# A change to a kernel

A Trainium2 kernel in Tile for eight cores. Each change is traced through the code before it is run; then its result is given, and at the end why.

## The inputs

From the reference program:

~~~python
D_MODEL = 1024
BATCH = 1
SEQ = 512
DEPTH = 2
DEC_BATCH = 1
DEC_SEQ = 256
PAST_LEN = 128
HEAD_DIM = 64
A_WIDTH = D_MODEL // 2
A_HEADS = A_WIDTH // HEAD_DIM
B_WIDTH = D_MODEL - A_WIDTH
IN_AB = 3 * A_WIDTH + 3 * B_WIDTH
DILATED_BRANCHES = ((128, 1), (512, 4), (2048, 16))
CONV_WIDTH = 3
ROPE_THETA = 500000.0
ROPE_DIM = HEAD_DIM // 4
RWKV_HEAD = 64
RWKV_HEADS = D_MODEL // RWKV_HEAD
DECAY_LORA = 64
AAA_LORA = 64
GATE_LORA = 128
GN_EPS = 64e-5
N_MEM = 256
CA_HEADS = 4
CA_HEAD_DIM = D_MODEL // CA_HEADS
FF_RAW = -(-8 * D_MODEL // 3)
D_FF = -(-FF_RAW // 256) * 256
N_EVEN = (DEPTH + 1) // 2
N_ODD = DEPTH // 2
RMS_EPS = 1e-6
NEG_INF = -1e30
kernel_name = 'hybrid_dilated_conv_rwkv7_encoder'
~~~

The reference program's inputs, by name, type and shape, before any split over the cores:

~~~text
x_prompt: bfloat16 [1, 512, 1024]
x_sample: bfloat16 [1, 256, 1024]
mem_prompt: bfloat16 [1, 256, 1024]
mem_sample: bfloat16 [1, 256, 1024]
norm_mix: bfloat16 [2, 1024]
norm_cross: bfloat16 [2, 1024]
norm_mem: bfloat16 [2, 1024]
norm_ffn: bfloat16 [2, 1024]
norm_final: bfloat16 [1024]
ab_w_in: bfloat16 [1, 1024, 3072]
ab_w_out: bfloat16 [1, 1024, 1024]
ab_conv: bfloat16 [1, 3, 512]
rw_mu: bfloat16 [1, 6, 1024]
rw_wr: bfloat16 [1, 1024, 1024]
rw_wk: bfloat16 [1, 1024, 1024]
rw_wv: bfloat16 [1, 1024, 1024]
rw_wo: bfloat16 [1, 1024, 1024]
rw_w0: bfloat16 [1, 2, 1024]
rw_w1: bfloat16 [1, 2, 1024, 64]
rw_w2: bfloat16 [1, 2, 64, 1024]
rw_a0: bfloat16 [1, 2, 1024]
rw_a1: bfloat16 [1, 2, 1024, 64]
rw_a2: bfloat16 [1, 2, 64, 1024]
rw_g1: bfloat16 [1, 1024, 128]
rw_g2: bfloat16 [1, 128, 1024]
rw_kk: bfloat16 [1, 1024]
rw_ka: bfloat16 [1, 1024]
rw_rk: bfloat16 [1, 16, 64]
rw_lnx_w: bfloat16 [1, 1024]
rw_lnx_b: bfloat16 [1, 1024]
ca_wq: bfloat16 [2, 1024, 1024]
ca_wkv: bfloat16 [2, 1024, 2048]
ca_wo: bfloat16 [2, 1024, 1024]
ffn_wgu: bfloat16 [2, 1024, 5632]
ffn_wdown: bfloat16 [2, 2816, 1024]
~~~

## The kernel

This version passes the check below. Parts that the changes do not touch are left out, as marked.

~~~python
import numpy as np
import concourse.bass as bass
import concourse.tile as tile
from concourse import mybir
from concourse.kernels.custom_comms.mesh import (
    tile_mesh_allgather_device,
    tile_mesh_alltoall_device,
)
BF = mybir.dt.bfloat16
F32 = mybir.dt.float32
ACTF = mybir.ActivationFunctionType
ALU = mybir.AluOpType
# ... lines 13 to 60 left out
        self.tc, self.ins, self.stack = tc, ins, []
# ... lines 62 to 66 left out
class K:
    def __init__(self, tc, ins, outs):
        self.tc, self.ins, self.outs = tc, ins, outs
# ... lines 70 to 72 left out
        self.V, self.A, self.G, self.PE, self.SP = nc.vector, nc.scalar, nc.gpsimd, nc.tensor, nc.sync
# ... lines 74 to 78 left out
    def ps(self, name="ps", side=None):
        return self.bank([128, 512], F32, name, side)
# ... lines 81 to 83 left out
        ins = self.tc.keep_in_program_order(self.A.preload_act_table_set(name))
# ... lines 85 to 97 left out
        for dst, src in parts(t):
# ... lines 99 to 121 left out
    def rnorm(self, gcol, outs, after=None):
        V, A, PE, G = self.V, self.A, self.PE, self.G
# ... lines 124 to 126 left out
        sq = act.tile([128, 8, 96], BF, name="sq", tag="sq")
# ... lines 128 to 136 left out
        A.activation(out=r[:], in_=r[:], func=ACTF.Exp, scale=-0.5)
# ... lines 138 to 158 left out
        self.A.copy(out=hi, in_=src)
        self.V.tensor_tensor(out=lo, in0=src, in1=hi, op=ALU.subtract)
    def setup(self):
        tc, nc, ins = self.tc, self.nc, self.ins
        V, A, PE, G, SP = self.V, self.A, self.PE, self.G, self.SP
# ... lines 164 to 170 left out
        self.ident = c.tile([128, 128], BF, name="ident")
        G.dma_start(out=self.ident[:], in_=self.id_d[:, :])
# ... lines 173 to 182 left out
        G.dma_start(out=rows[32:40, :], in_=ins["norm_final"].rearrange("(k c) -> k c", c=128))
        G.dma_start(out=rows[40:88, :], in_=ins["rw_mu"].rearrange("o i (k c) -> (o i k) c", c=128))
        rows2 = c.tile([12, 128], BF, name="rows2")
        V.memset(rows2[:], 0.0)
        G.dma_start(out=rows2[9:12, 64:128], in_=ins["ab_conv"][0])
        G.dma_start(out=rows2[0:2, :], in_=ins["rw_w0"][0])
        G.dma_start(out=rows2[2:4, :], in_=ins["rw_a0"][0])
        for i, nm in enumerate(("rw_kk", "rw_ka")):
            G.dma_start(out=rows2[4 + i:5 + i, :], in_=ins[nm][:, :])
        G.dma_start(out=rows2[6:7, :], in_=ins["rw_rk"].rearrange("o h c -> o (h c)"))
# ... lines 193 to 197 left out
        self.chan = c.tile([128, 12], F32, name="chan")
        p = self.psb("prow")
        PE.transpose(p[:, 0:32], rowsA[:], self.ident[0:32, 0:32])
        V.tensor_scalar(out=self.gainsA[:], in0=p[:, 0:32], scalar1=32.0, scalar2=None, op0=ALU.mult)
# ... lines 202 to 209 left out
        self.V.tensor_copy(out=self.chan[:], in_=p[:, 96:108])
        self.V.tensor_scalar(out=self.gains[:, 0:40], in0=p[:, 0:40], scalar1=32.0, scalar2=None, op0=ALU.mult)
        self.V.tensor_copy(out=self.gains[:, 40:88], in_=p[:, 40:88])
    def load_tok(self, pool, srcs, name, tag):
        tiles = []
# ... lines 215 to 219 left out
    def feature_major(self, tiles, out_bf, stat, n):
        V, A, PE = self.V, self.A, self.PE
        T = n * 128
# ... lines 223 to 225 left out
        for k in range(8):
# ... lines 227 to 230 left out
            sq = self.s0.tile([128, T], BF, name="fsq", tag="fsq", bufs=2)
# ... lines 232 to 237 left out
        A.activation(out=stat[:, 0:T], in_=stat[:, 0:T], func=ACTF.Exp, scale=-0.5)
# ... lines 239 to 243 left out
    def stage0(self, send, kvs0):
        tc, nc, ins = self.tc, self.nc, self.ins
        V, A, PE, G, SP = self.V, self.A, self.PE, self.G, self.SP
# ... lines 247 to 254 left out
        SP.dma_start(out=own[0:64, :], in_=ins["x_prompt"][0][bass.ds(self.pid * 64, 64), :])
        SP.dma_start(out=own[64:96, :], in_=ins["x_sample"][0][bass.ds(self.pid * 32, 32), :])
        rope = s0.tile([16, 2, 768], F32, name="rope")
        SP.dma_start(out=rope[:], in_=self.rope_d[:, :, :])
        perm = s0.tile([16, 16], F32, name="perm")
        SP.dma_start(out=perm[:], in_=self.perm_d[:, :])
# ... lines 261 to 269 left out
        G.dma_start(out=bias[:].rearrange("p a b -> p (a b)"), in_=self.bias_d[:, :])
# ... lines 271 to 274 left out
        for _ in self.feature_major(xt, xT, rs, 6):
# ... lines 276 to 284 left out
        ks = s0.tile([128, 2, 768], BF, name="ks")
# ... lines 286 to 318 left out
        pv = self.psb("pv")
        for i in range(6):
            PE.transpose(pv[:, i * 64:(i + 1) * 64], vT[:, 128 * i:128 * i + 128], self.ident[0:64, 0:64])
        A.copy(out=vtok[:], in_=pv[:, 0:384].rearrange("p (i d) -> p i d", i=6))
# ... lines 323 to 330 left out
        def conv(o, L):
# ... lines 332 to 339 left out
            c0 = 64 if o else 0
# ... lines 341 to 343 left out
        for o, L in SEQS:
            conv(o, L)
        tiles = [(o, L, i) for o, L in SEQS for i in range(L // 128)]
        def scores(o, L, i):
            q0 = o + 128 * i
            p = self.ps("sc")
            b0 = 384 - 128 * i
# ... lines 351 to 366 left out
        for n_, (o, L, i) in enumerate(tiles):
# ... lines 368 to 383 left out
            if i == nt - 1:
                n = L // 8
                c0 = 64 if o else 0
# ... lines 387 to 389 left out
        for k in range(8):
            PE.transpose(po[:, k * 96:(k + 1) * 96], own[:, k * 128:(k + 1) * 128], self.ident[0:96, 0:96])
        V.tensor_copy(out=self.x[:], in_=po[:, 0:768].rearrange("p (k t) -> p k t", k=8))
        self.rcol = self.const.tile([128, 4], F32, name="rcol")
        p = self.ps("prc")
        for t in range(4):
            PE.matmul(p[:, t:t + 1], lhsT=self.rm[0:1, 128 * t:128 * t + 128], rhs=self.one1[0:1, 0:1], start=True, stop=True)
        V.tensor_copy(out=self.rcol[:], in_=p[:, 0:4])
        for _ in self.mem_kv(0, wmh, wm[0], kvs0, s0):
            pass
    def mem_kv(self, l, hi, lo, kv, pool, kf=None):
        V, A, PE = self.V, self.A, self.PE
        mT, rm, rcol = self.mT, self.rm, self.rcol
        p = self.ps("pk")
        i = 0
        for ww in (hi, lo):
# ... lines 406 to 408 left out
            yield
        kf = pool.tile([128, 512], F32, name="kf", tag="kf", bufs=1) if kf is None else kf
        V.tensor_tensor(out=kf[:, 0:512], in0=p[:], in1=rm[:], op=ALU.mult)
        self.split(kf[:, 0:512], kv[:, 0:512], kv[:, 512:1024])
        p = self.ps("pvv")
        wl = (hi, lo) if l == 0 else (hi,)
        n = 8 * len(wl)
        for t in range(4):
# ... lines 417 to 421 left out
            yield
        if l == 0:
            vf = pool.tile([128, 512], F32, name="vf", tag="vf", bufs=1)
# ... lines 425 to 430 left out
    def add_res(self, half, pv):
        s = slice(4 * half, 4 * half + 4)
        self.V.tensor_tensor(out=self.x[:, s, :], in0=pv, in1=self.x[:, s, :], op=ALU.add)
    def cross(self, l, kv):
        V, A, PE, G = self.V, self.A, self.PE, self.G
# ... lines 436 to 445 left out
        def ev(half, pv):
            s = slice(4 * half, 4 * half + 4)
            A.activation(out=qf[:, s, :], in_=pv, func=ACTF.Copy, scale=1.0 / 16)
            A.copy(out=qh[:, s, :], in_=qf[:, s, :])
# ... lines 450 to 453 left out
        for b in range(2):
            p = self.ps("csc")
# ... lines 456 to 474 left out
        for b in range(8):
            PE.transpose(pt[:, 96 * b:96 * b + 96], pr[:, b // 2, 128 * (b % 2):128 * (b % 2) + 128], self.ident[0:96, 0:96])
        pT = act.tile([128, 8, 96], BF, name="cpT", tag="sq")
        ptv = pt[:, 0:768].rearrange("p (b t) -> p b t", b=8)
        V.tensor_copy(out=pT[:, 0:4, :], in_=ptv[:, 0:4, :])
        A.copy(out=pT[:, 4:8, :], in_=ptv[:, 4:8, :])
# ... lines 481 to 483 left out
        for half in range(2):
            p = self.ps("cpo")
# ... lines 486 to 497 left out
            s = slice(4 * half, 4 * half + 4)
            A.copy(out=oh[:, s, :], in_=pv)
# ... lines 500 to 502 left out
    def ffn(self, l, extra, nx, mid=None):
        V, A, PE = self.V, self.A, self.PE
# ... lines 505 to 509 left out
        for j in range(11):
# ... lines 511 to 513 left out
            gu.append(parts)
        slots = list(extra) if isinstance(extra, (list, tuple)) else [extra] * nx
        gus = [self.wslot(gu[j], slots[j - 2] if 2 <= j < 2 + len(slots) else None) for j in range(11)]
        if mid is not None:
# ... lines 518 to 520 left out
        for j in range(11):
            wv = gus[j][:].rearrange("p (k n) -> p k n", k=8)
            p = self.ps("pgu")
# ... lines 524 to 527 left out
            th = act.tile([128, 2, 96], F32, name="th", tag="th", bufs=3)
            self.recent = [A.activation(out=th[:], in_=pv[:, 0:2, :], func=ACTF.Tanh, scale=0.5)]
            V.scalar_tensor_tensor(out=th[:], in0=th[:], scalar=1.0, in1=pv[:, 0:2, :], op0=ALU.add, op1=ALU.mult)
# ... lines 531 to 534 left out
        for s in range(6):
# ... lines 536 to 538 left out
            ds.append(self.wslot(parts))
        wf = lambda k, m: ds[k // 4][:, (k % 4) * 1024 + m * 128:(k % 4) * 1024 + m * 128 + 128]
        def ev(half, pv):
            s = slice(4 * half, 4 * half + 4)
            V.scalar_tensor_tensor(out=self.x[:, s, :], in0=pv, scalar=0.5, in1=self.x[:, s, :], op0=ALU.mult, op1=ALU.add)
        self.proj(wf, (hT,), 22, ev, "pdn")
    def final(self):
        V, A, PE, SP = self.V, self.A, self.PE, self.SP
# ... lines 547 to 550 left out
        for k in range(8):
            PE.transpose(p[0:96, 128 * k:128 * k + 128], y[:, k, :], self.ident[:])
        tok = act.tile([96, 1024], BF, name="tok")
        V.tensor_copy(out=tok[:, 0:512], in_=p[0:96, 0:512])
        A.copy(out=tok[:, 512:1024], in_=p[0:96, 512:1024])
        every = act.tile([96, 8, 1024], BF, name="every")
        tile_mesh_allgather_device(self.tc, every[:], tok[:], "R P F -> S P R F", replica_groups=GROUPS)
        SP.dma_start(out=self.outs[0][0].rearrange("(r t) d -> t r d", r=8), in_=every[0:64, :, :])
        SP.dma_start(out=self.outs[1][0].rearrange("(r t) d -> t r d", r=8), in_=every[64:96, :, :])
    def rwkv_tables(self):
        i = np.arange(128)
        same = (i[:, None] // 64) == (i[None, :] // 64)
        lt = (i[:, None] < i[None, :]) & same
        gt = (i[:, None] > i[None, :]) & same
# ... lines 565 to 567 left out
        mk = [np.concatenate([-f(s), f(s | eye), f(s | eye), -f(s.T & ~same16)], 1) for s in (lt, gt)]
# ... lines 569 to 573 left out
        ms = [-f(m.T) * m16 for m in (lt, gt)]
        tab = np.concatenate(mk + [blk, blk / 64] + ms + [m16, e16, e64, scan], 1)
        return np.ascontiguousarray(tab, np.float32)
    def rwkv_prep(self, pool):
        nc, ins = self.nc, self.ins
        V, A, PE, G, SP = self.V, self.A, self.PE, self.G, self.SP
        tab_d = nc.inline_tensor(self.rwkv_tables(), name="rw_tab")
        self.tab = pool.tile([128, 1152 + 512 + 80 + 780], BF, name="rwtab")
        G.dma_start(out=self.tab[:], in_=tab_d[:, :])
# ... lines 583 to 587 left out
        gm = self.g_mix[1].unsqueeze(1).to_broadcast([128, 6, 8])
        G.tensor_tensor(out=cf[:, 1], in0=muv, in1=gm, op=ALU.mult)
        G.tensor_tensor(out=cf[:, 0], in0=gm, in1=cf[:, 1], op=ALU.subtract)
        G.tensor_scalar(out=cf[:, 1], in0=cf[:, 1], scalar1=0.5, scalar2=None, op0=ALU.mult)
        self.Wctx = self.tc.sbuf_pool(name="rwW", bufs=1, side="right", reuse_waits="tile")
# ... lines 593 to 597 left out
        for g in (3, 4, 5, 1, 0, 2):
            for src, c0 in gsrc[g]:
                SP.dma_start(out=self.W[g][:, 1, :, c0:c0 + src.shape[1]], in_=src.rearrange("(k p) n -> p k n", p=128))
        for g in (3, 4, 5, 1, 0, 2):
            for j in range(2):
                G.tensor_tensor(out=self.W[g][:, j], in0=self.W[g][:, 1], in1=cf[:, j, (0, 2, 3, 1, 4, 5)[g], :].unsqueeze(2).to_broadcast([128, 8, 128]), op=ALU.mult)
        self.w2 = w2 = pool.tile([128, 5, 128], BF, name="w2")
        G.memset(w2[:], 0.0)
        for d in range(2):
            SP.dma_start(out=w2[64 * d:64 * d + 64, d, :], in_=ins["rw_w2"][0, d])
            SP.dma_start(out=w2[64 * d:64 * d + 64, 2 + d, :], in_=ins["rw_a2"][0, d])
        SP.dma_start(out=w2[:, 4, :], in_=ins["rw_g2"][0])
        self.wh1 = pool.tile([128, 8, 256], BF, name="wh1")
        self.hc = hc = pool.tile([128, 6], F32, name="hc")
        G.tensor_scalar(out=hc[:, 0:4], in0=self.chan[:, 0:4], scalar1=0.5, scalar2=None, op0=ALU.mult)
        G.tensor_scalar(out=hc[:, 4:5], in0=self.chan[:, 5:6], scalar1=0.5, scalar2=None, op0=ALU.mult)
        G.tensor_scalar(out=hc[:, 5:6], in0=self.chan[:, 5:6], scalar1=-0.5, scalar2=1.0, op0=ALU.mult, op1=ALU.add)
        self.gne = pool.tile([128, 1], F32, name="gne")
        G.memset(self.gne[:], 64e-5)
    def rwkv(self):
        tc, nc, ins = self.tc, self.nc, self.ins
        V, A, PE, G, SP = self.V, self.A, self.PE, self.G, self.SP
        CW = 0.5 * float(np.exp(-0.5))
        SEG = ((0, 512, 1), (512, 256, 515))
# ... lines 622 to 625 left out
        ms16 = lambda d: tab[:, 1280 + 128 * d:1408 + 128 * d]
# ... lines 627 to 629 left out
        U = lambda d, h, b: (d * 2 + h) * 6 + b
        with tc.sbuf_pool(name="rw", bufs=1, reuse_waits="tile") as rw:
            AR = rw.tile([128, 2, 6, 2, 128], BF, name="AR")
            BK = rw.tile([128, 2, 2, 768], BF, name="BK")
            Vt = rw.tile([128, 6, 128], BF, name="Vt")
# ... lines 635 to 639 left out
            ks = rw.tile([128, 768], BF, name="ks")
            A16 = rw.tile([128, 24, 128], BF, name="A16")
            X = rw.tile([128, 24, 16], BF, name="X")
            Bt = rw.tile([128, 2, 2, 6, 128], BF, name="Bt")
            ctx = tc.sbuf_pool(name="rwx", bufs=1, reuse_waits="tile")
            rx = ctx.__enter__()
            t = lambda nm, dt=BF, **kw: rx.tile([128, 768], dt, name=nm, **kw)
            rT, kT, vT, hw, ha = t("rT"), t("kT"), t("vT"), t("hw"), t("ha")
            with tc.sbuf_pool(name="rwa", bufs=1, reuse_waits="tile") as ra:
# ... lines 649 to 658 left out
                with tc.collective(replica_groups=GROUPS, shared_outs=[xall[:], pqall[:]], sems=2) as cc:
                    inc = cc.remote_dma_broadcast_einops(xall[:], mine[:].rearrange("p k t -> p (k t)"), remote_sem=cc.sems[0], repeat="R p f -> S p R f")
                    for g in range(3):
                        p = self.ps("pq")
# ... lines 663 to 665 left out
                        pqc = A.copy(out=pq[:, g], in_=p[:, 0:192].rearrange("p (j t) -> p j t", j=2))
                    inc2 = cc.remote_dma_broadcast_einops(pqall[:], pq[:].rearrange("p g j t -> p (g j t)"), remote_sem=cc.sems[1], repeat="R p f -> S p R f")
# ... lines 668 to 672 left out
                tha, (kk, kkr) = [[rt[:, o + 768 * d:o + 768 * d + 768] for d in range(2)] for o in (3120, 4656)]
                for d in range(2):
                    G.memset(th65[d][:, :, 0:1], 0.0)
                hs = ra.tile([128, 768], F32, name="hs")
# ... lines 677 to 682 left out
                for k in range(8):
                    V.tensor_copy(out=xo[:, k, 1:513].rearrange("p (r t) -> p r t", r=8), in_=xv[:, k, :, 0:64])
                    with tc.issue_after(pqc.ins):
                        A.copy(out=xo[:, k, 515:771].rearrange("p (r t) -> p r t", r=8), in_=xv[:, k, :, 64:96])
                    for o, L, b in SEG:
                        c0 = 64 if o else 0
                        (G if o else V).tensor_tensor(out=xv[:, k, :, c0:c0 + L // 8], in0=r8(xo[:, k, b - 1:b - 1 + L]), in1=r8(xo[:, k, b + 1:b + 1 + L]), op=ALU.add)
                def base(g, dst, seg=SEG):
                    for o, L, b in seg:
                        p = self.ps("rwb")
# ... lines 693 to 696 left out
                        A.copy(out=dst[:, o:o + L], in_=p[:, 0:L])
                base(1, kT)
                pv = pqall[:].rearrange("p r (g j t) -> p g j r t", g=3, j=2)
                tanhs = []
                for g, dst in ((0, hs), (1, ha), (2, hg)):
                    for o, L, b in SEG:
                        c0 = 64 if o else 0
                        n = L // 8
                        E = G if g == 2 else V
                        E.tensor_copy(out=r8(qo[:, g, b:b + L]), in_=pv[:, g, 1, :, c0:c0 + n])
                        E.tensor_tensor(out=r8(dst[:, o:o + L]), in0=r8(qo[:, g, b - 1:b - 1 + L]), in1=pv[:, g, 0, :, c0:c0 + n], op=ALU.add)
                        E.tensor_tensor(out=dst[:, o:o + L], in0=dst[:, o:o + L], in1=qo[:, g, b + 1:b + 1 + L], op=ALU.add)
                        if g == 0:
                            with ext:
                                tanhs.append(A.activation(out=hw[:, o:o + L], in_=hs[:, o:o + L], func=ACTF.Tanh))
                def hid(d):
                    for o, L, b in SEG:
                        s = slice(o, o + L)
                        p = self.ps("uw")
                        PE.matmul(p[:, 0:L], lhsT=w2[:, d, :], rhs=hw[:, s], start=True, stop=True)
                        with ext:
                            tanhs.append(A.activation(out=th65[d][:, o // 64:(o + L) // 64, 1:65], in_=p[:, 0:L].rearrange("p (c t) -> p c t", t=64), func=ACTF.Tanh, scale=0.5, bias=hc[:, d:d + 1]))
                        p = self.ps("ua")
                        PE.matmul(p[:, 0:L], lhsT=w2[:, 2 + d, :], rhs=ha[:, s], start=True, stop=True)
                        with ext:
                            tanhs.append(A.activation(out=tha[d][:, s], in_=p[:, 0:L], func=ACTF.Tanh, scale=0.5, bias=hc[:, 2 + d:3 + d]))
                hid(0)
                V.tensor_scalar(out=kkr[:], in0=kT[:], scalar1=self.chan[:, 4:5], scalar2=None, op0=ALU.mult)
                V.tensor_tensor(out=kk[:], in0=kkr[:], in1=kkr[:], op=ALU.mult)
                rn = pqall[:].rearrange("p r n -> p (r n)")[:, 0:1536].bitcast(F32)
                base(0, rT, SEG[0:1])
                for o, L, b in SEG:
                    s = slice(o, o + L)
                    p = self.ps("kn")
# ... lines 731 to 737 stand in the diff
                with lnt:
                    A.activation(out=rn, in_=rn, func=ACTF.Ln)
                    A.activation(out=rn, in_=rn, func=ACTF.Exp, scale=-0.5)
                V.tensor_tensor(out=kk[:], in0=kkr[:], in1=rn, op=ALU.mult)
                base(0, rT, SEG[1:2])
                kd = [kkr, kd1]
                def elem(d):
                    z = th65[d]
                    V.tensor_scalar(out=z[:, :, 1:65], in0=z[:, :, 1:65], scalar1=1.0, scalar2=None, op0=ALU.add)
                    V.tensor_tensor_scan(th[d], scan, th[d], 0.0, ALU.mult, ALU.add)
                    with lnt:
                        A.activation(out=Ec[:, d, :].unsqueeze(2), in_=z[:, :, 64:65], func=ACTF.Exp, scale=-CW)
                    inc, exc = z[:, :, 1:65], z[:, :, 0:64]
                    if d:
                        V.tensor_copy(out=tot[:].unsqueeze(2), in_=z[:, :, 64:65])
                        V.tensor_tensor(out=z, in0=tot[:].unsqueeze(2).to_broadcast([128, 12, 65]), in1=z, op=ALU.subtract)
                        inc, exc = exc, inc
                    at, rt_, bh, kh = AR[:, d, :, 0, :], AR[:, d, :, 1, :], BK[:, d, 0, :], BK[:, d, 1, :]
                    bc2 = lambda a: a.rearrange("p (b c) t -> p b c t", c=2)
                    bt = lambda a: a.rearrange("p b (c t) -> p b c t", c=2)
                    with lnt:
                        A.activation(out=c12(bh), in_=inc, func=ACTF.Exp, scale=CW)
                    with lnt:
                        A.activation(out=bt(rt_), in_=bc2(inc), func=ACTF.Exp, scale=-CW)
                    with lnt:
                        A.activation(out=bt(at), in_=bc2(exc), func=ACTF.Exp, scale=-CW)
                    V.tensor_scalar(out=kd[d][:], in0=tha[d][:], scalar1=hc[:, 4:5], scalar2=hc[:, 5:6], op0=ALU.mult, op1=ALU.add)
# ... lines 765 to 771 stand in the diff
                    V.tensor_tensor(out=rt_, in0=b6(rT[:]), in1=rt_, op=ALU.mult)
                elem(0)
# ... lines 774 to 785 stand in the diff
                    for b in bs:
                        u = U(d, h, b)
                        hs = slice(64 * h, 64 * h + 64)
                        ts = slice(128 * b, 128 * b + 128)
                        p = self.ps("amat", d)
                        PE.matmul(p[:, 0:256], lhsT=BK[hs, d, 1, ts], rhs=AR[hs, d, b, :, :].rearrange("p a t -> p (a t)"), start=True, stop=True)
                        PE.matmul(p[:, 256:384], lhsT=BK[hs, d, 0, ts], rhs=AR[hs, d, b, 1, :], start=True, stop=True)
                        PE.matmul(p[:, 384:512], lhsT=AR[hs, d, b, 0, :], rhs=BK[hs, d, 0, ts], start=True, stop=True)
                        A.copy(out=M[:, u, 256:512], in_=p[:, 256:512])
                        V.tensor_tensor(out=M[:, u, 0:256], in0=p[:, 0:256], in1=mk(d)[:, 0:256], op=ALU.mult)
                def apost(d, h):
                    us = slice(U(d, h, 0), U(d, h, 0) + 6)
                    bc = lambda m: m.unsqueeze(1).to_broadcast([128, 6, 128])
                    V.tensor_tensor(out=A16[:, us, :], in0=M[:, us, 384:512], in1=bc(ms16(d)), op=ALU.mult)
                    G.tensor_copy(out=X[:, us, :], in_=e16.unsqueeze(1).to_broadcast([128, 6, 16]))
                    G.tensor_tensor(out=M[:, us, 384:512], in0=M[:, us, 384:512], in1=bc(mk(d)[:, 384:512]), op=ALU.mult)
                    G.tensor_tensor(out=M[:, us, 256:384], in0=M[:, us, 256:384], in1=bc(mk(d)[:, 256:384]), op=ALU.mult)
                def tok(d):
                    for i, src in enumerate((lambda b: AR[:, d, b, 0, :], lambda b: BK[:, d, 0, 128 * b:128 * b + 128], lambda b: BK[:, d, 1, 128 * b:128 * b + 128])):
                        p = self.psb("tok", d)
                        for b in range(6):
                            PE.transpose(p[:, 128 * b:128 * b + 128], src(b), self.ident[:])
                        pv = p[:, 0:768].rearrange("p (b n) -> p b n", b=6)
                        if i == 0:
                            for h in range(2):
                                A.activation(out=R[:, U(d, h, 0):U(d, h, 0) + 6, 0:64], in_=pv[:, :, 64 * h:64 * h + 64], func=ACTF.Copy, scale=-1.0)
                        else:
                            A.copy(out=Bt[:, d, i - 1], in_=pv)
                def akv(d):
                    for h in range(2):
                        p = self.ps("akv", d)
                        for b in range(6):
# ... lines 818 to 836 stand in the diff
                p = self.psb("vt")
                for b in range(6):
                    PE.transpose(p[:, 128 * b:128 * b + 128], vT[:, 128 * b:128 * b + 128], self.ident[:])
                A.copy(out=Vt[:], in_=p[:, 0:768].rearrange("p (b n) -> p b n", b=6))
                kf = re_.tile([128, 512], F32, name="kf1")
                mem = self.mem_kv(1, self.wh1, self.wkv1, self.kvs1, None, kf)
                for h in range(2):
                    for b in range(6):
                        amat(1, h, (b,))
                        horner(0)
                        next(mem, None)
# ... lines 848 to 858 stand in the diff
                    PE.matmul(p[:, 0:L], lhsT=blk, rhs=ks[:, s], start=True, stop=True)
                    V.tensor_tensor(out=bonus[:, s], in0=p[:, 0:L], in1=vT[:, s], op=ALU.mult)
            ctx.__exit__(None, None, None)
            with tc.sbuf_pool(name="rwm", bufs=1, reuse_waits="tile") as rm:
                Ya = rm.tile([128, 24, 128], BF, name="Ya")
                GI = rm.tile([128, 2, 12, 128], BF, name="GI")
                EN = rm.tile([128, 2, 12, 64], BF, name="EN")
                S = rm.tile([128, 2, 12, 64], BF, name="S")
                QT = rm.tile([128, 2, 6, 128], BF, name="QT")
                G.memset(GI[:], 0.0)
                DT = lambda u: M[:, u, 0:128]
                KT = lambda u: M[:, u, 384:512]
                def solve(d):
                    for q in range(4 * d, 4 * d + 4):
                        qs = slice(3 * q, 3 * q + 3)
                        (V if q % 2 else G).tensor_tensor(out=M[:, qs, 0:128].rearrange("p u (q j) -> p u q j", j=16),
                                        in0=X[:, qs, :].unsqueeze(2).to_broadcast([128, 3, 8, 16]),
                                        in1=m16.rearrange("p (q j) -> p q j", j=16).unsqueeze(1).to_broadcast([128, 3, 8, 16]), op=ALU.mult)
                    for q in range(3 * d, 3 * d + 3):
                        p = self.ps("kt", d)
                        pv = p[:].rearrange("p (u t) -> p u t", u=4)
                        for i in range(4):
                            PE.matmul(pv[:, i, :], lhsT=M[:, 4 * q + i, 384:512], rhs=DT(4 * q + i), start=True, stop=True)
                        A.copy(out=M[:, 4 * q:4 * q + 4, 384:512], in_=pv)
                def siter(d, it):
                    for q in range(3 * d, 3 * d + 3):
                        p = self.ps("yy", d)
                        pv = p[:].rearrange("p (u t) -> p u t", u=4)
                        for i in range(4):
                            u = 4 * q + i
                            PE.matmul(pv[:, i, :], lhsT=DT(u), rhs=R[:, u, :], start=True, stop=(it == 0))
                            if it:
                                PE.matmul(pv[:, i, :], lhsT=KT(u), rhs=Ya[:, u, :], start=False, stop=True)
                        if (q + it) % 2:
                            A.copy(out=Ya[:, 4 * q:4 * q + 4, :], in_=pv)
                        else:
                            V.tensor_copy(out=Ya[:, 4 * q:4 * q + 4, :], in_=pv)
                def trans(d):
                    for b0, nb in ((0, 4), (4, 2)):
                        for c in range(2):
                            cs = slice(64 * c, 64 * c + 64)
                            p = self.ps("gn", d)
                            pv = p[:].rearrange("p (b n) -> p b n", b=4)
                            for bi in range(nb):
                                b = b0 + bi
                                for h in range(2):
                                    hs = slice(64 * h, 64 * h + 64)
                                    u = U(d, h, b)
                                    PE.matmul(pv[hs, bi, 0:64], lhsT=Ya[cs, u, 0:64], rhs=Bt[cs, d, 0, b, hs], start=True, stop=True)
                                    PE.matmul(pv[hs, bi, 64:128], lhsT=Bt[cs, d, 0, b, hs], rhs=Ya[cs, u, 64:128], start=True, stop=False)
                                    PE.matmul(pv[hs, bi, 64:128], lhsT=Bt[cs, d, 1, b, hs], rhs=Vt[cs, b, hs], start=False, stop=True)
                            sel = lambda ap: ap.rearrange("p (b c) n -> p b c n", c=2)[:, b0:b0 + nb, c, :]
                            for h in range(2):
                                hs = slice(64 * h, 64 * h + 64)
                                V.tensor_tensor(out=sel(GI[hs, d])[:, :, hs], in0=pv[hs, 0:nb, 0:64],
                                                in1=e64[hs].unsqueeze(1).to_broadcast([64, nb, 64]), op=ALU.add)
                            V.tensor_tensor(out=sel(EN[:, d]), in0=pv[:, 0:nb, 64:128],
                                            in1=sel(Ec[:, d].unsqueeze(2)).to_broadcast([128, nb, 64]), op=ALU.mult)
                def qt(d):
                    for b0, nb in ((0, 4), (4, 2)):
                        p = self.ps("qt", d)
                        pv = p[:].rearrange("p (b n) -> p b n", b=4)
                        for bi in range(nb):
                            for h in range(2):
                                u = U(d, h, b0 + bi)
                                PE.matmul(pv[64 * h:64 * h + 64, bi, :], lhsT=Ya[:, u, 0:64], rhs=M[:, u, 256:384], start=True, stop=True)
                        V.tensor_tensor(out=QT[:, d, b0:b0 + nb, :], in0=pv[:, 0:nb, :], in1=AR[:, d, b0:b0 + nb, 1, :], op=ALU.add)
                chains = []
                for d in range(2):
                    for c0, n in ((0, 8), (8, 4)):
# ... lines 929 to 936 stand in the diff
                            a, nx = o[step], o[step + 1]
                            if step == 0:
                                G.tensor_copy(out=S[:, d, nx, :], in_=EN[:, d, a, :])
                                continue
                            p = self.ps("ch", d)
# ... lines 942 to 965 stand in the diff
                rs = rm.tile([128, 768], F32, name="grs")
                gt = rm.tile([128, 768], BF, name="gt")
                sd = rm.tile([128, 8, 96], BF, name="rsend")
                for o, L, b in SEG:
                    s = slice(o, o + L)
                    p = self.ps("gate")
                    PE.matmul(p[:, 0:L], lhsT=w2[:, 4, :], rhs=hg[:, s], start=True, stop=True)
# ... lines 973 to 980 stand in the diff
                    A.activation(out=ysq[:, s], in_=yc[:, s], func=ACTF.Square)
                    p = self.ps("var")
                    PE.matmul(p[:, 0:L], lhsT=blkm, rhs=ysq[:, s], start=True, stop=True)
                    with glt:
                        A.activation(out=rs[:, s], in_=p[:, 0:L], func=ACTF.Ln, bias=self.gne[:])
# ... lines 986 to 1014 stand in the diff
                rv = self.const.tile([128, 8, 96], BF, name="rrecv")
                tile_mesh_alltoall_device(tc, rv[:], sd[:], replica_groups=GROUPS)
# ... lines 1017 to 1027 stand in the diff
            kvs0 = p0.tile([128, 2048], BF, name="kvs0")
            sh = p0.tile([128, 8, 192], BF, name="send")
            recv = p0.tile([128, 8, 192], BF, name="recv")
            big = p0.tile([128, 20480], BF, name="big")
            self.big = big
            with tc.sbuf_pool(name="s0", bufs=1) as s0:
                self.s0 = s0
                xp, xs = self.ins["x_prompt"][0], self.ins["x_sample"][0]
                self.xt = []
                for i, src in enumerate([xp[128 * i:128 * i + 128, :] for i in range(4)] + [xs[128 * i:128 * i + 128, :] for i in range(2)]):
                    self.SP.dma_start(out=big[:, 1024 * i:1024 * i + 1024], in_=src)
                    self.xt.append(big[:, 1024 * i:1024 * i + 1024])
# ... lines 1040 to 1043 left out
            self.kvctx = tc.sbuf_pool(name="kvp0", bufs=1, side="right", reuse_waits="tile")
            kv0 = self.kvctx.__enter__().tile([128, 8, 2048], BF, name="kv0")
            tile_mesh_allgather_device(tc, kv0[:], kvs0[:], "R P F -> S P R F", replica_groups=GROUPS)
            with tc.sbuf_pool(name="act0", bufs=1, reuse_waits="tile") as self.act:
                self.layer0_rest(kv0, recv, [big[:, 4096 * i:4096 * i + 4096] for i in range(5)])
    def layer0_rest(self, kv0, recv, wts0):
        wab = self.ins["ab_w_out"][0]
        slots = []
        for s in range(2):
            def parts(t, s=s):
                v = t[:].rearrange("p (r n) -> p r n", r=4)
                return [(v[64 * b:64 * b + 64, :, :], wab[512 * b + 256 * s:512 * b + 256 * s + 256, :].rearrange("(r p) n -> p r n", p=64)) for b in range(2)]
# ... lines 1056 to 1083 stand in the diff
    def run(self):
        tc, nc = self.tc, self.nc
        with tc.sbuf_pool(name="const", bufs=1) as self.const, \
                tc.sbuf_pool(name="wts", bufs=NSLOT) as self.wp, \
                tc.psum_pool(name="psum", bufs=4) as self.psum:
            self.x = self.const.tile([128, 8, 96], F32, name="x")
            self.kvs1 = self.const.tile([128, 1536], BF, name="kvs1")
# ... lines 1091 to 1098 left out
~~~

## The check

Each version is built for the chip and then run in the instruction-level simulator with its race detector on. The run must end, and the outputs must be finite and agree with the reference within bounds. A version can fail by a data race, a semaphore race, a deadlock, NaN or inf, wrong values, a read of memory that it has not written, or a refusal by the build. The simulator fills memory that was never written with NaN and refuses most reads of bytes that still belong to an earlier tile. Tile gives a tile its slot at its first write; tiles of one tag take their slots in the order in which the code first writes them, while other ready work may be reordered; a deadlock over slots is found when the kernel is built. The race detector takes semaphore waits and drains, with what follows from them, as order. Queue order serves between TensorE's matmuls and transposes, except in the row-tile case below; on another engine it does not order a compute instruction's write after an earlier compute instruction's read, whatever the distance. It also counts as data races, when nothing orders them, two engines on one PSUM bank and 32-partition quadrant, reads included; two matmuls from different row tiles of one tiling mode into one bank and quadrant; and two Pool instructions in which different Q7 cores both read or both write the same 16 partitions, the cores being counted from each operand's start partition. A wait on an engine's compute instruction covers its earlier compute instructions. Most reads of SBUF or PSUM bytes last written under another tensor's name are refused, padding included.

## Change 1, to the kernel above

~~~diff
--- before.py
+++ after.py
@@ -731,7 +731,7 @@
                     PE.matmul(p[:, 0:L], lhsT=blk, rhs=kk[:, s], start=True, stop=True)
                     V.tensor_scalar(out=rn[:, s], in0=p[:, 0:L], scalar1=1e-24, scalar2=None, op0=ALU.max)
                 hid(1)
-                with tc.issue_after(tanhs[-1].ins), tc.issue_after(tanhs[-2].ins):
+                with tc.issue_after(tanhs[5].ins):
                     A.activation(out=hg[:], in_=hg[:], func=ACTF.Tanh, scale=0.5)
                 G.tensor_scalar(out=hg[:], in0=hg[:], scalar1=0.5, scalar2=0.5, op0=ALU.mult, op1=ALU.add)
                 lnt = self.table(LNEXP, tanhs)
@@ -765,7 +765,7 @@
                     V.tensor_tensor(out=kd[d][:], in0=kT[:], in1=kd[d][:], op=ALU.mult)
                     ap = tha[d]
                     V.tensor_scalar(out=ap, in0=ap, scalar1=0.5, scalar2=0.5, op0=ALU.mult, op1=ALU.add)
-                    G.tensor_tensor(out=ap, in0=kk, in1=ap, op=ALU.mult)
+                    V.tensor_tensor(out=ap, in0=kk, in1=ap, op=ALU.mult)
                     V.tensor_tensor(out=kh, in0=kd[d][:], in1=bh, op=ALU.mult)
                     V.tensor_tensor(out=at, in0=b6(kk), in1=at, op=ALU.mult)
                     V.tensor_tensor(out=bh, in0=ap, in1=bh, op=ALU.mult)
@@ -774,12 +774,12 @@
                 base(2, vT)
                 elem(1)
                 G.tensor_tensor(out=ks[:], in0=kd[0][:], in1=kd[1][:], op=ALU.add)
-                V.scalar_tensor_tensor(out=ks[:], in0=ks[:], scalar=self.chan[:, 6:7], in1=rT[:], op0=ALU.mult, op1=ALU.mult)
             self.Wctx.__exit__(None, None, None)
             mctx = tc.sbuf_pool(name="rwM", bufs=1, side="right", reuse_waits="tile")
             mpool = mctx.__enter__()
             M = mpool.tile([128, 24, 512], BF, name="M")
             R = mpool.tile([128, 24, 128], BF, name="R")
+            A2 = mpool.tile([128, 12, 128], BF, name="A2")
             with tc.sbuf_pool(name="rwe", bufs=1, reuse_waits="tile") as re_:
                 t = lambda nm, dt=BF, **kw: re_.tile([128, 768], dt, name=nm, **kw)
                 def amat(d, h, bs):
@@ -818,19 +818,36 @@
                             PE.matmul(p[:, 64 * b:64 * b + 64], lhsT=M[:, U(d, h, b), 0:128], rhs=Vt[:, b, 64 * h:64 * h + 64], start=True, stop=True)
                         A.copy(out=R[:, U(d, h, 0):U(d, h, 0) + 6, 64:128], in_=p[:, 0:384].rearrange("p (b n) -> p b n", b=6))
                 e6 = e16.unsqueeze(1).to_broadcast([128, 6, 16])
-                def horner(d):
+                def horner(d, sq=False, last=False):
                     for h in range(2):
                         u0 = U(d, h, 0)
+                        W16 = A2[:, u0 - 12:u0 - 6, :] if sq else A16[:, u0:u0 + 6, :]
+                        Xs = X[:, u0:u0 + 6, :]
+                        add = Xs if last else e6
                         p = self.ps("horn", d)
                         pv = p[:, 0:96].rearrange("p (u j) -> p u j", u=6)
                         if h:
-                            PE.matmul(pv, lhsT=self.ident[:], rhs=e6, start=True, stop=True)
+                            PE.matmul(pv, lhsT=self.ident[:], rhs=add, start=True, stop=True)
                         for i in range(6):
-                            PE.matmul(pv[:, i, :], lhsT=A16[:, u0 + i, :], rhs=X[:, u0 + i, :], start=(h == 0), stop=True, skip_group_check=True)
+                            PE.matmul(pv[:, i, :], lhsT=W16[:, i, :], rhs=X[:, u0 + i, :], start=(h == 0), stop=True, skip_group_check=True)
                         if h:
-                            A.copy(out=X[:, u0:u0 + 6, :], in_=pv)
+                            A.copy(out=Xs, in_=pv)
                         else:
-                            V.tensor_tensor(out=X[:, u0:u0 + 6, :], in0=pv, in1=e6, op=ALU.add)
+                            V.tensor_tensor(out=Xs, in0=pv, in1=add, op=ALU.add)
+                def square(q):
+                    p = self.ps("sqt", 1)
+                    pv = p[:].rearrange("p (u t) -> p u t", u=4)
+                    for i in range(4):
+                        h, b = divmod(4 * q + i, 6)
+                        hs = slice(64 * h, 64 * h + 64)
+                        PE.matmul(pv[:, i, :], lhsT=BK[hs, 1, 0, 128 * b:128 * b + 128], rhs=AR[hs, 1, b, 0, :], start=True, stop=True)
+                    T16 = re_.tile([128, 4, 128], BF, name="T16", tag="T16", bufs=3)
+                    V.tensor_tensor(out=T16[:], in0=pv, in1=ms16(0).unsqueeze(1).to_broadcast([128, 4, 128]), op=ALU.mult)
+                    p = self.ps("sqa", 1)
+                    pv = p[:].rearrange("p (u t) -> p u t", u=4)
+                    for i in range(4):
+                        PE.matmul(pv[:, i, :], lhsT=T16[:, i, :], rhs=A16[:, 12 + 4 * q + i, :], start=True, stop=True)
+                    A.copy(out=A2[:, 4 * q:4 * q + 4, :], in_=pv)
                 for h in range(2):
                     amat(0, h, range(6))
                     apost(0, h)
@@ -848,11 +865,14 @@
                     apost(1, h)
                 for _ in mem:
                     pass
+                for q in range(3):
+                    square(q)
+                    horner(0)
                 tok(0)
                 akv(0)
-                for it in range(3):
-                    horner(0)
-                    horner(1)
+                for it in range(2):
+                    horner(1, True)
+                V.scalar_tensor_tensor(out=ks[:], in0=ks[:], scalar=self.chan[:, 6:7], in1=rT[:], op0=ALU.mult, op1=ALU.mult)
                 for o, L, b in SEG:
                     s = slice(o, o + L)
                     p = self.ps("bon")
@@ -929,8 +949,33 @@
                         o = list(range(c0, c0 + n))
                         chains.append((d, o if d == 0 else o[::-1]))
                 zero = {(d, o[0]) for d, o in chains}
+                GRP = ((4, 512), (2, 256), (0, 0))
+                yps = [None] * 3
+                def ymm(d):
+                    for g, (b0, o) in enumerate(GRP):
+                        if yps[g] is None:
+                            yps[g] = self.ps("yo", g % 2)
+                        for h in range(2):
+                            hs = slice(64 * h, 64 * h + 64)
+                            for bi in range(2):
+                                u = U(d, h, b0 + bi)
+                                oo = yps[g][hs, 128 * bi:128 * bi + 128]
+                                PE.matmul(oo, lhsT=Vt[:, b0 + bi, hs], rhs=M[:, u, 128:256], start=(d == 0 and bi == 0), stop=True, skip_group_check=True)
+                                PE.matmul(oo, lhsT=Ya[:, u, 64:128], rhs=M[:, u, 256:384], start=False, stop=True, skip_group_check=True)
+                def yms(d, gs):
+                    for g in gs:
+                        b0 = GRP[g][0]
+                        for h in range(2):
+                            hs = slice(64 * h, 64 * h + 64)
+                            for bi in range(2):
+                                for c in range(2):
+                                    ch = 2 * (b0 + bi) + c
+                                    if (d, ch) not in zero:
+                                        PE.matmul(yps[g][hs, 128 * bi + 64 * c:128 * bi + 64 * c + 64], lhsT=S[hs, d, ch, :],
+                                                  rhs=QT[hs, d, b0 + bi, 64 * c:64 * c + 64], start=False, stop=True, skip_group_check=True)
                 def chain(dd):
                     for step in range(7):
+                        yield
                         for d, o in chains:
                             if d != dd or step + 1 >= len(o):
                                 continue
@@ -942,24 +987,28 @@
                             PE.matmul(p[:, 0:64], lhsT=GI[:, d, a, :], rhs=S[:, d, a, :], start=True, stop=True)
                             V.scalar_tensor_tensor(out=S[:, d, nx, :], in0=p[:, 0:64], scalar=Ec[:, d, a:a + 1], in1=EN[:, d, a, :], op0=ALU.mult, op1=ALU.add)
                 solve(0)
-                for it in range(12):
-                    horner(1)
-                    if it % 3 == 2:
-                        siter(0, it // 3)
-                    if it == 3:
+                for it in range(5):
+                    horner(1, True)
+                    if it < 4:
+                        siter(0, it)
+                    if it == 1:
                         tok(1)
                         akv(1)
+                horner(1, False, True)
                 solve(1)
                 trans(0)
                 siter(1, 0)
                 qt(0)
                 siter(1, 1)
-                chain(0)
+                for _ in chain(0):
+                    pass
+                ymm(0)
                 siter(1, 2)
+                yms(0, (0, 1, 2))
                 siter(1, 3)
                 trans(1)
                 qt(1)
-                chain(1)
+                ymm(1)
                 yb = rm.tile([128, 768], BF, name="yb")
                 yc = rm.tile([128, 768], F32, name="yc")
                 ysq = rm.tile([128, 768], BF, name="ysq")
@@ -973,8 +1022,10 @@
                     A.copy(out=gt[:, s], in_=p[:, 0:L])
                 G.tensor_scalar(out=bonus[:], in0=bonus[:], scalar1=self.chan[:, 8:9], scalar2=None, op0=ALU.add)
                 glt = self.table(LNEXP)
-                def norm(o, L, b):
+                def norm(g):
+                    o, L = GRP[g][1], 256
                     s = slice(o, o + L)
+                    A.copy(out=yb[:, s], in_=yps[g][:, 0:L])
                     p = self.ps("mean")
                     PE.matmul(p[:, 0:L], lhsT=blkm, rhs=yb[:, s], start=True, stop=True)
                     V.tensor_tensor(out=yc[:, s], in0=yb[:, s], in1=p[:, 0:L], op=ALU.subtract)
@@ -986,29 +1037,22 @@
                     A.activation(out=rs[:, s], in_=rs[:, s], func=ACTF.Exp, scale=-0.5)
                     V.tensor_tensor(out=yc[:, s], in0=yc[:, s], in1=rs[:, s], op=ALU.mult)
                     V.scalar_tensor_tensor(out=yc[:, s], in0=yc[:, s], scalar=self.chan[:, 7:8], in1=bonus[:, s], op0=ALU.mult, op1=ALU.add)
-                    n = L // 8
-                    c0 = 64 if o else 0
-                    V.tensor_tensor(out=sd[:, :, c0:c0 + n], in0=yc[:, s].rearrange("p (r t) -> p r t", r=8),
-                                    in1=gt[:, s].rearrange("p (r t) -> p r t", r=8), op=ALU.mult)
-                for si, (b0, nb) in ((1, (4, 2)), (0, (0, 4))):
-                    for h in range(2):
-                        hs = slice(64 * h, 64 * h + 64)
-                        p = self.ps("yo", h)
-                        mm, ms = [], []
-                        for bi in range(nb):
-                            b = b0 + bi
-                            o = p[hs, 128 * bi:128 * bi + 128]
-                            for d in range(2):
-                                u = U(d, h, b)
-                                mm.append((o, Vt[:, b, hs], M[:, u, 128:256]))
-                                mm.append((o, Ya[:, u, 64:128], M[:, u, 256:384]))
-                                for c in range(2):
-                                    if (d, 2 * b + c) not in zero:
-                                        ms.append((o[:, 64 * c:64 * c + 64], S[hs, d, 2 * b + c, :], QT[hs, d, b, 64 * c:64 * c + 64]))
-                        for i, (oo, l, r) in enumerate(mm + ms):
-                            PE.matmul(oo, lhsT=l, rhs=r, start=(i == 0), stop=True, skip_group_check=True)
-                        A.copy(out=yb[hs, 128 * b0:128 * (b0 + nb)], in_=p[hs, 0:128 * nb])
-                    norm(*SEG[si])
+                    dst = sd[:, :, 64:96] if g == 0 else sd[:, o // 64:o // 64 + 4, 0:64]
+                    nr = 8 if g == 0 else 4
+                    V.tensor_tensor(out=dst, in0=yc[:, s].rearrange("p (r t) -> p r t", r=nr),
+                                    in1=gt[:, s].rearrange("p (r t) -> p r t", r=nr), op=ALU.mult)
+                ch = chain(1)
+                for _ in range(4):
+                    next(ch)
+                yms(1, (0, 1))
+                next(ch)
+                norm(0)
+                next(ch)
+                norm(1)
+                for _ in ch:
+                    pass
+                yms(1, (2,))
+                norm(2)
                 mctx.__exit__(None, None, None)
                 self.kvctx = tc.sbuf_pool(name="kvp1", bufs=1, side="right", reuse_waits="tile")
                 self.kv1 = self.kvctx.__enter__().tile([128, 8, 1536], BF, name="kv1")
@@ -1017,11 +1061,6 @@
                 tile_mesh_allgather_device(tc, self.kv1[:], self.kvs1[:], "R P F -> S P R F", replica_groups=GROUPS)
                 self.rv_gate = self.kv1[0:1, 0, 0:1]
                 self.proj(wo, (rv,), 8, self.add_res, "rwo")
-    def dump(self, name):
-        if getattr(self.nc, "dbg_outs", None) is None:
-            return
-        d = self.nc.dram_tensor("dbg_" + name, [128, 768], F32, kind="ExternalOutput")
-        self.SP.dma_start(out=d[:, :], in_=self.x[:].rearrange("p k t -> p (k t)"))
     def layer0(self):
         tc = self.tc
         with tc.sbuf_pool(name="p0", bufs=1) as p0:
@@ -1056,28 +1095,22 @@
             slots.append(self.wslot(parts))
         wf = lambda k, m: slots[k // 4][:, (k % 4) * 1024 + m * 128:(k % 4) * 1024 + m * 128 + 128]
         self.proj(wf, (recv[:, :, 0:96], recv[:, :, 96:192]), 8, self.add_res, "pab")
-        self.dump("mix0")
         self.cross(0, kv0)
-        self.dump("ca0")
         kvg = recv[0:1, 0, 0:1]
         self.kvctx.__exit__(None, None, None)
         self.rwctx = self.tc.sbuf_pool(name="rww", bufs=1, side="right", reuse_waits="tile")
         rww = self.rwctx.__enter__()
         self.gate, self.gskip, self.ngate = kvg, 7, 2
         self.ffn(0, wts0, 5, lambda: self.rwkv_prep(rww))
-        self.dump("ffn0")
     def layer1(self):
         tc = self.tc
         self.rwkv()
-        self.dump("mix1")
         with tc.sbuf_pool(name="act1", bufs=1, reuse_waits="tile") as self.act, \
                 tc.sbuf_pool(name="wts2", bufs=5, side="right", reuse_waits="tile") as wts2:
             kv1 = self.kv1
             self.cross(1, kv1)
-            self.dump("ca1")
             self.gate, self.gskip, self.ngate = self.rv_gate, 3, 5
             self.ffn(1, [self.mT[:].rearrange("p k t -> p (k t)")] + [wts2] * 5, 6)
-            self.dump("ffn1")
             self.final()
         self.kvctx.__exit__(None, None, None)
         self.rwctx.__exit__(None, None, None)
~~~

### Trace

1. Hunks in order.
 - The `hg` Tanh moves its issue edges from `tanhs[-1]`, `tanhs[-2]` to `tanhs[5]`.
 - In `elem`, `ap = kk * ap` moves from G to V.
 - The scalar multiply on `ks` moves from the `rwa` block to the `rwe` block.
 - A new tile `A2` [128, 12, 128] BF goes in `rwM`.
 - `horner` gains `sq` and `last`.
 - `square(q)` is new: two side-1 PSUM tiles, `T16` (bufs=3), and a write of `A2`.
 - The schedule of `horner` changes.
 - `GRP`, `yps`, `ymm` and `yms` keep three PSUM tiles open across the chains; `chain` becomes a generator.
 - `norm` takes a group of 256 columns, and `sd` is written by rank ranges.
 - `dump` and its calls go.

2. The Tanh edge. The list gets two entries from `g == 0` (0, 1), four from `hid(0)` (2 to 5) and four from `hid(1)` (6 to 9). Index 5 is therefore the last `tha[0]` activation and exists. Could Tanh land behind the LNEXP load? `self.table(LNEXP, tanhs)` has its body left out, and `hg` was not in `tanhs` before either. The printed lines do not decide it.

3. `V.tensor_tensor(out=ap, in0=kk, in1=ap)`: all operands are in SBUF and start at partition 0, so they share a quadrant. The neighbours are V instructions whose dependences Tile turns into waits. The operands are legal.

4. The `ks` multiply. `ks` belongs to `rw`, `rT` to `rx`, and `rx` closes only at `ctx.__exit__`, after the `bon` loop. G writes `ks` inside `rwa`, V updates it before `PE.matmul(... rhs=ks[:, s])`. The names are live.

5. Arithmetic of the series. Side 0 formerly ran 12 + 3 = 15 trips and now runs 12 inside the `amat(1, ...)` loop plus 3 beside `square`, again 15. Side 1 runs 2 + 5 = 7 trips with A², giving the even powers 0 to 14, then `horner(1, False, True)` adds Aᵀ times that to `Xs`: powers 0 to 15. Is the square oriented correctly? The first product is BKᵀ·AR, the transpose of the product kept in columns 384:512. Its mask `ms16(0)` is `-f(gt) * m16` after the transpose in `ms`, which is the transpose of `ms16(1)`. Then T16ᵀ·A16 is A·A. The values agree.

6. Indices of `A2`: u0 is 12 or 18, so slices 0:6 and 6:12; `square` writes 0:4, 4:8, 8:12. All 12 are written before the first `horner(1, True)`. `A16[:, 12 + 4q + i]` was written by `apost(1, h)`, and `X` for side 1 by the same function.

7. The PSUM writes of `square` now need a hand run. The lines are `h, b = divmod(4 * q + i, 6)`, `hs = slice(64 * h, 64 * h + 64)` and `PE.matmul(pv[:, i, :], lhsT=BK[hs, 1, 0, ...], rhs=AR[hs, 1, b, 0, :], ...)`.
 - q = 0: units 0, 1, 2, 3 give h = 0 throughout. Every matmul contracts over partitions 0:64, row tile 0.
 - q = 1: units 4, 5 give h = 0, b = 4, 5; units 6, 7 give h = 1, b = 0, 1. The first two are on rows 0:64, the last two on rows 64:128.
 - q = 2: units 8 to 11 give h = 1 throughout.
 The output `pv[:, i, :]` covers 128 partitions, so all four quadrants, and columns 128i to 128i+127 of a single 2 KiB bank.

8. Does anything order the q = 1 matmul i = 1 (rows 0:64) before i = 2 (rows 64:128)? Both have K = 64 and M = 128, hence the same tiling mode. Their columns 128:256 and 256:384 are disjoint, but the Trainium skill's PSUM page says two TensorE writes from different row tiles into one bank × quadrant collide, at 4 or more fp32 columns with error 1004. Queue order does not serve across row tiles under the check. Tile gives two TensorE instructions only queue order. The operands `BK` and `AR` for side 1 were finished in `elem(1)`, so matmul i = 2 brings no wait that could cover i = 1. The V read of `pv` comes only after i = 3. Nothing in the printed lines orders the pair.

9. Does other code show such mixing? `amat` takes one `self.ps("amat", d)` per (h, b), so each bank sees one row group. `trans` takes a new `self.ps("gn", d)` inside `for c in range(2)`, so each bank holds one `cs`. Neither mixes rows within a bank and quadrant; q = 1 of `square` does.

10. The second product, `lhsT=T16[:, i, :]`, has K = 128 and is one row tile. `A.copy` to `A2` reads PSUM into SBUF, legal. `T16` is used three times with bufs=3.

11. The held banks. `yps` asks for sides 0, 1, 0, leaving other buffers of four per side if `bank` splits by side; that body is left out. In `ymm(0)` the first matmul per half has start=True at bi = 0, which clears the bank over that half's quadrants; bi = 1 then finds clear bits and overwrites, and everything later adds. `ymm(1)` never starts. In `yms`, h = 0 reads rows 0:64 and writes partitions 0:64; h = 1 reads 64:128 and writes 64:128. The quadrants are disjoint, so row tiles do not meet.

12. The chain. Four `next(ch)` calls run steps 0, 1, 2. For d = 1 the orders are 7..0 and 11..8, so `S` holds 6, 5, 4 and 10, 9, 8. `yms(1, (0, 1))` reads 8 to 10 and 4 to 6, skipping zeros 11 and 7. Steps 3 to 6 write 3, 2, 1, 0 before `yms(1, (2,))`. Every read has its writer.

13. `norm`: g = 0 covers 512:768 into `sd[:, :, 64:96]` (8 × 32); g = 1 covers 256:512 into ranks 4:8, 64 each; g = 2 covers 0:256 into ranks 0:4. Shapes agree. Space grows by 3072 bytes for `A2` and 3072 for `T16`; the total cannot be formed.

14. Weighing. The values, indices and accumulation bits hold. The fault is `square(1)`: row tiles 0 and 64 write one bank and all quadrants with no wait between, on every schedule. A data race over PSUM is the forecast; an unseen space or slot limit is a weaker alternative.

Verdict before the run: it fails with a data race (chance of passing: 5 in 100).

### Result

The version failed with a data race.

~~~text
concourse.bass_interp.WorkerRaceCondition: Worker process crashed during simulation: 1 (exit code 1), 2 (exit code 1), 3 (exit code 1), 4 (exit code 1), 5 (exit code 1), 6 (exit code 1), 7 (exit code 1), 8 (exit code 1)
Worker 1 raised bass_rust.PsumBankConflict: PSUM bank conflict (core 0): PE WRITE(sqt_2982) and the earlier PE WRITE(sqt_2982) both use PSUM bank 6, partitions 0-31, and nothing orders them: the earlier instruction is PE instruction #3760 and engine PE is only synchronized with PE instructions through #3722. PSUM collision: two Tensor Engine matmuls from different row tiles (stationary operands at SBUF partitions 0 and 64, tiling mode 64x128) write the same PSUM bank quadrant (partitions 0-127 and 0-127) without ordering. The PE array runs different row tiles of one tiling mode concurrently; o [cut]
Prior Instruction I-2984 :  PE Matmult out=[dt.float32@sqt_2982_set+128:[[512, 128], [1, 128]]] in=[dt.bfloat16@AR_2157_set+2816:[[3072, 64], [1, 128]], dt.bfloat16@BK_2158_set+2176:[[3072, 64], [1, 128]]] start_tensor_calc=True stop_tensor_calc=True tile_size=(64, 128) tile_position=(0, 0) ldweights=False  layer=timed_kernel
Current Instruction I-2985 :  PE Matmult out=[dt.float32@sqt_2982_set+256:[[512, 128], [1, 128]]] in=[dt.bfloat16@AR_2157_set+198144:[[3072, 64], [1, 128]], dt.bfloat16@BK_2158_set+198144:[[3072, 64], [1, 128]]] start_tensor_calc=True stop_tensor_calc=True tile_size=(64, 128) tile_position=(64, 0) ldweights=False  layer=timed_kernel
Prior Instruction Traceback:
File "kernel.py", line 1131, in kernel
K(tc, ins, outs).run()
File "kernel.py", line 1129, in run
self.layer1()
File "kernel.py", line 1107, in layer1
self.rwkv()
File "kernel.py", line 869, in rwkv
~~~

## Trying a fix

Steps 7 and 8 found it: `square(1)` puts units 5 and 6 into `sqt_2982`, I-2984 at tile_position (0, 0), I-2985 at (64, 0), unordered in bank 6. Each `sqt` bank must take one head; groups of three units do that, since six divides by three.

~~~diff
--- before.py
+++ after.py
@@ -838,15 +838,15 @@
                     p = self.ps("sqt", 1)
                     pv = p[:].rearrange("p (u t) -> p u t", u=4)
-                    for i in range(4):
-                        h, b = divmod(4 * q + i, 6)
+                    for i in range(3):
+                        h, b = divmod(3 * q + i, 6)
                         hs = slice(64 * h, 64 * h + 64)
                         PE.matmul(pv[:, i, :], lhsT=BK[hs, 1, 0, 128 * b:128 * b + 128], rhs=AR[hs, 1, b, 0, :], start=True, stop=True)
-                    T16 = re_.tile([128, 4, 128], BF, name="T16", tag="T16", bufs=3)
-                    V.tensor_tensor(out=T16[:], in0=pv, in1=ms16(0).unsqueeze(1).to_broadcast([128, 4, 128]), op=ALU.mult)
+                    T16 = re_.tile([128, 3, 128], BF, name="T16", tag="T16", bufs=3)
+                    V.tensor_tensor(out=T16[:], in0=pv[:, 0:3, :], in1=ms16(0).unsqueeze(1).to_broadcast([128, 3, 128]), op=ALU.mult)
                     p = self.ps("sqa", 1)
                     pv = p[:].rearrange("p (u t) -> p u t", u=4)
-                    for i in range(4):
-                        PE.matmul(pv[:, i, :], lhsT=T16[:, i, :], rhs=A16[:, 12 + 4 * q + i, :], start=True, stop=True)
-                    A.copy(out=A2[:, 4 * q:4 * q + 4, :], in_=pv)
+                    for i in range(3):
+                        PE.matmul(pv[:, i, :], lhsT=T16[:, i, :], rhs=A16[:, 12 + 3 * q + i, :], start=True, stop=True)
+                    A.copy(out=A2[:, 3 * q:3 * q + 3, :], in_=pv[:, 0:3, :])
                 for h in range(2):
                     amat(0, h, range(6))
@@ -866,7 +866,8 @@
                 for _ in mem:
                     pass
-                for q in range(3):
+                for q in range(4):
                     square(q)
-                    horner(0)
+                    if q:
+                        horner(0)
                 tok(0)
                 akv(0)
~~~

Groups 0 and 1 hold head 0 only, groups 2 and 3 head 1 only, so no `sqt` bank sees two row tiles. The four groups fill `A2` units 0 to 11, reads stop at the three written units, and `horner(0)` keeps its three trips. `T16` shrinks to 2304 bytes over three buffers; its fourth use waits for the first. The remaining risk lies in the held `yps` banks and the LNEXP order, both resting on left-out bodies. Chance of passing: 83 in 100.

The patched version passed the check.

The pass confirms the regrouping: a `sqt` bank now takes products of one `h`, so the fault is cured with no wait added between the `sqt` matmuls; the patched version was not run on a chip. One head per bank is sufficient but not the only way: a wait between the products of the two heads would order them too. The squaring of A stays. It gives up some batching: four calls of `square` take eight PSUM tiles where three took six, and the fourth `T16` shares three buffers. The printed `amat` and `trans` show no other place to mend.

## Why change 1 failed

The deciding rule stands in the check and on the Trainium skill's PSUM page: queue order does not serve between row tiles of one tiling mode that write one bank and quadrant, although their columns are disjoint. Before the change `square` did not exist, and the 64-row products of `amat` took a fresh tile for one head and block. A chip would be harmed (not run): the page measured error 1004 for such writes at four or more fp32 columns, and these have 128.

The trace in hindsight. Steps 7 and 8 decided it, and both hold. Recounted: 15 side-0 trips, 7 side-1 trips plus the final one giving powers 0 to 15, and 3072 bytes each for `A2` and `T16` in the failing version. Step 2 rested on the left-out body of `self.table`, step 11 on that of `bank`, step 13 on an unformed space total. The weaker space or slot alternative of step 14 is settled: the failing version reached simulation, and the patched version, with `T16` at 2304 bytes, passed.

To carry over. When matmuls with 64-partition operands are batched into one PSUM tile, list each matmul's operand start partition and output quadrants per batch. Where consecutive units fill the batches and the outputs share quadrants, as here, a batch size that does not divide the units per half puts two row tiles into one bank and quadrant, which queue order does not protect when they are of one tiling mode; they then need separate banks or quadrants, or a wait or an explicit drain between them.
